# A change to a kernel

A Trainium2 kernel in Tile. Each change is traced through the code before it is run; then its result is given, and at the end why.

## The inputs

From the reference program:

~~~python
D_MODEL = 1024
BATCH = 1
SEQ = 256
DEPTH = 2
PLE_DIM = 256
HEAD_DIM = 64
DIFF_HEADS = 4
DIFF_QK = 2 * HEAD_DIM
DIFF_V = 2 * HEAD_DIM
FOX_HEADS = 4
FOX_DIM = HEAD_DIM
RET_HEADS = 4
RET_DIM = HEAD_DIM
WA = DIFF_HEADS * DIFF_V
WB = FOX_HEADS * FOX_DIM
WC = RET_HEADS * RET_DIM
MIX_WIDTH = WA + WB + WC
IN_SIZES = (DIFF_HEADS * DIFF_QK, DIFF_HEADS * DIFF_QK, WA, WB, WB, WB, FOX_HEADS, WC, WC, WC, WC)
IN_COLS = sum(IN_SIZES)
Q_BLOCK = 128
RET_CHUNK = 128
RET_THETA = 10000.0
D_FF_DENSE = 2816
N_EXPERTS = 8
TOP_K = 2
D_FF_EXPERT = 3584
N_DENSE = (DEPTH + 1) // 2
N_MOE = DEPTH // 2
EPS = 1e-6
NEG_INF = -1e30
kernel_name = "hymba_diff_fox_retnet_moe_trunk"
_drawn_inputs = setup_inputs
def setup_inputs(seed: int = 0) -> dict:
    key = jax.random.key(seed)
    ks = jax.random.split(key, 26)
    f32 = jnp.float32
    def nrm(k, shape, scale):
        return jax.random.normal(k, shape, f32) * scale
    def gain(k, shape):
        return 1.0 + 0.05 * jax.random.normal(k, shape, f32)
    return {
        "x": nrm(ks[0], (BATCH, SEQ, D_MODEL), 1.0),
        "p": nrm(ks[1], (DEPTH, BATCH, SEQ, PLE_DIM), 1.0),
        "norm_mix": gain(ks[2], (DEPTH, D_MODEL)),
        "w_in": nrm(ks[3], (DEPTH, D_MODEL, IN_COLS), D_MODEL ** -0.5),
        "b_forget": 3.0 + 0.5 * jax.random.normal(ks[4], (DEPTH, FOX_HEADS), f32),
        "lambda_q1": nrm(ks[5], (DEPTH, HEAD_DIM), 0.1),
        "lambda_k1": nrm(ks[6], (DEPTH, HEAD_DIM), 0.1),
        "lambda_q2": nrm(ks[7], (DEPTH, HEAD_DIM), 0.1),
        "lambda_k2": nrm(ks[8], (DEPTH, HEAD_DIM), 0.1),
        "diff_subln": gain(ks[9], (DEPTH, DIFF_V)),
        "ret_gn": gain(ks[10], (DEPTH, WC)),
        "w_out": nrm(ks[11], (DEPTH, MIX_WIDTH, D_MODEL), MIX_WIDTH ** -0.5),
        "norm_ffn": gain(ks[12], (DEPTH, D_MODEL)),
        "dense_w_gate": nrm(ks[13], (N_DENSE, D_MODEL, D_FF_DENSE), D_MODEL ** -0.5),
        "dense_w_up": nrm(ks[14], (N_DENSE, D_MODEL, D_FF_DENSE), D_MODEL ** -0.5),
        "dense_w_down": nrm(ks[15], (N_DENSE, D_FF_DENSE, D_MODEL), D_FF_DENSE ** -0.5),
        "router": nrm(ks[16], (N_MOE, D_MODEL, N_EXPERTS), D_MODEL ** -0.5),
        "moe_w_gate": nrm(ks[17], (N_MOE, N_EXPERTS, D_MODEL, D_FF_EXPERT), D_MODEL ** -0.5),
        "moe_w_up": nrm(ks[18], (N_MOE, N_EXPERTS, D_MODEL, D_FF_EXPERT), D_MODEL ** -0.5),
        "moe_w_down": nrm(ks[19], (N_MOE, N_EXPERTS, D_FF_EXPERT, D_MODEL), D_FF_EXPERT ** -0.5),
        "ple_norm": gain(ks[20], (DEPTH, D_MODEL)),
        "ple_gate": nrm(ks[21], (DEPTH, D_MODEL, D_MODEL), D_MODEL ** -0.5),
        "ple_proj": nrm(ks[22], (DEPTH, PLE_DIM, D_MODEL), PLE_DIM ** -0.5),
        "final_norm": gain(ks[23], (D_MODEL,)),
    }
def setup_inputs(seed=0):
    import zlib
    import numpy as np
    out = dict(_drawn_inputs(seed))
    spreads = {}
    factors = {'ple_norm': 4.411}
    for name, (base, spread) in spreads.items():
        noise = np.random.default_rng([zlib.crc32(name.encode()), seed]).standard_normal(out[name].shape)
        drawn = base * np.exp(spread * noise) if base else spread * noise
        out[name] = __import__('jax').numpy.asarray(drawn.astype(out[name].dtype))
    for name, factor in factors.items():
        out[name] = (out[name] * factor).astype(out[name].dtype)
    return out
~~~

## The kernel

This version passes the check below. Parts that the changes do not touch are left out, as marked.

~~~python
import math
from contextlib import ExitStack
import numpy as np
import concourse.bass as bass
import concourse.tile as tile
from concourse import mybir
from concourse.bass import ds
from concourse._compat import with_exitstack
FT = mybir.dt.float32
FR = mybir.dt.float32r
I32 = mybir.dt.int32
AF = mybir.ActivationFunctionType
OP = mybir.AluOpType
PSUM = bass.MemoryType.PSUM
D = 1024
S = 256
NT = 2
KD = D // 128
DEPTH = 2
PLE = 256
FD = 2816
FE = 3584
NE = 8
CAP = 128
EPS = 1e-6
NEG = -1e30
QA, KA, VA, QB, KB, VB, FB, QC, KC, VC, GC, END = 0, 512, 1024, 1536, 1792, 2048, 2304, 2308, 2564, 2820, 3076, 3332
_WIDTHS = [("ident", 128), ("mask", 384), ("tri", 128), ("cos", 256), ("sin", 256), ("decay", 4 * 256),
           ("slots", 128), ("below", 64), ("crow", 3), ("experts", 8)]
_AT = {}
# ... lines 31 to 34 left out
NCONST = _n
WMAX = 8 * 260
def _constants():
    c = np.zeros((128, NCONST), np.float32)
    def put(name, a):
        lo, hi = _AT[name]
        c[:, lo:hi] = np.asarray(a, np.float64).reshape(128, hi - lo)
# ... lines 42 to 76 left out
def hymba_trunk(ctx: ExitStack, tc: tile.TileContext, A: dict, out: bass.AP, stop=None, cap=CAP, dump=None):
    nc = tc.nc
    V, G, ACT, PE = nc.vector, nc.gpsimd, nc.scalar, nc.tensor
    pool = lambda name, bufs=1, **k: ctx.enter_context(tc.tile_pool(name=name, bufs=bufs, **k))
    scoped = lambda name, bufs=1, side="left": tc.tile_pool(name=name, bufs=bufs, side=side, reuse_waits="tile")
    cp = pool("consts")
    small = pool("small", 4)
    psum = pool("psum", 4, space=PSUM)
    gp = pool("gains", 1)
    def mmtile():
        return psum.tile([128, 512], FT, name="mm", tag="mm")
    def aux():
        return psum.tile([128, 512], FT, name="aux", tag="aux")
    h = cp.tile([128, NT, D], FT, name="h")
    ident = cp.tile([128, 128], FT, name="ident")
    mhalf = cp.tile([128, 8], FT, name="mhalf")
    G.memset(mhalf, -0.5)
    ones = cp.tile([128, 128], FT, name="ones")
    G.memset(ones, 1.0)
    C = {}
    def load(t, src):
        nc.sync.dma_start(t, src)
        return t
    def const(name, p):
        lo, hi = _AT[name]
        C[name] = load(p.tile([128, hi - lo], FT, name="c_" + name), A["consts"][:, lo:hi])
        return C[name]
    def bcast(row, n, p, name, **k):
        return load(p.tile([128, n], FT, name=name, **k),
                    bass.AP(tensor=row.tensor, offset=row.offset, ap=[[0, 128], [1, n]]))
    HALF = (slice(0, 512), slice(512, 1024))
    def load_x(t):
        for n in range(2):
            load(h[:, t, HALF[n]], A["x"][0, t * 128:(t + 1) * 128, HALF[n]])
    g_row = gp.tile([128, D], FT, name="gain")
    load(g_row[0:1], A["norm_mix"][0:1])
    load_x(0)
    load(ident, A["consts"][:, _AT["ident"][0]:_AT["ident"][1]])
    gain_0 = [aux() for n in range(2)]
    for n in range(2):
        PE.matmul(gain_0[n], ones[0:1], g_row[0:1, HALF[n]], start=True, stop=True)
    work = pool("work", 1)
    class Ring:
        def __init__(self, p, raw, parts):
            self.p, self.raw, self.parts = p, raw, parts
            self.more, self.n = None, 0
        def widen(self, p, raw):
            self.more, self.extra, self.n = p, raw, 0
        def fetch(self, src, nk, n, pieces=1):
            p, bufs = self.p, self.raw
            if self.more is not None:
                at, all_ = self.n % (self.raw + self.extra), self.raw + self.extra
                if (at + 1) * self.extra // all_ > at * self.extra // all_:
                    p, bufs = self.more, self.extra
                self.n += 1
            r = p.tile([128, WMAX], FT, name="raw", tag="raw", bufs=bufs)
            v = r[:, :nk * n].rearrange("p (k n) -> p k n", k=nk)
            w = src.rearrange("(k p) n -> p k n", p=128)
            for j in range(pieces):
                k = slice(j * nk // pieces, (j + 1) * nk // pieces)
                load(v[:, k], w[:, k])
            return v, nk, n
        def unit(self, src, nk=None, n=None):
            v, nk, n = self.fetch(src, nk, n) if not isinstance(src, tuple) else src
            m = nk // 2
            hs, ls = [], []
            for k in (slice(0, m), slice(m, nk)):
                hi, lo = (self.p.tile([128, WMAX // 2], FR, name=z, tag=z, bufs=self.parts)[:, :m * n]
                          .rearrange("p (k n) -> p k n", k=m) for z in ("whi", "wlo"))
                self.split = (ACT.copy(hi, v[:, k]),
                              V.tensor_tensor(lo, v[:, k], hi.bitcast(FT), op=OP.subtract))
                hs.append(hi)
                ls.append(lo)
            return hs, ls
    def mm(o, a, b, start, stop):
        return PE.matmul(o, a, b, start=start, stop=stop, skip_group_check=True)
    def steps(o, unit, ks, cut, x, r, x_first, start, stop):
        ks = list(ks)
        m = len(ks) // 2
        todo = []
        for z, (wh, wl) in enumerate(zip(*unit)):
            for w, xs in ((wh, x), (wl, x[:1])):
                for j in range(m):
                    for y in xs:
                        todo.append((cut(w, j), y[:, ks[z * m + j], r]))
        for n, (w, y) in enumerate(todo):
            a, b = (y, w) if x_first else (w, y)
            last = mm(o, a, b, start and n == 0, stop and n == len(todo) - 1)
        return last
    def tok_mm(o, x, ks, unit, n0, n, t, start, stop):
        r = slice(t * 128, (t + 1) * 128)
        return steps(o, unit, ks, lambda w, j: w[:, j, n0:n0 + n], x, r, True, start, stop)
    def col_mm(o, x, ks, unit, c0, start, stop):
        steps(o, unit, ks, lambda w, j: w[:, j, c0:c0 + 128], x, slice(0, S), False, start, stop)
    def split(hi, lo, src):
        ACT.copy(hi, src)
        V.tensor_tensor(lo, src, hi.bitcast(FT), op=OP.subtract)
    def rsqrt_mean(ss, n, scale=1.0):
        v = small.tile([128, 8], FT, name="rs_v")
        r = small.tile([128, 8], FT, name="rs_r")
        G.tensor_scalar(v[:, :n], ss, scale, EPS, op0=OP.mult, op1=OP.add)
        G.tensor_tensor(r[:, :n], v[:, :n], mhalf[:, :n], op=OP.pow)
        return r
    sums = {}
    def squares(t, n):
        if t not in sums:
            sums[t] = small.tile([128, 2], FT, name="rms_ss")
        sq = work.tile([128, 512], FT, name="sq")
        ACT.activation(sq, h[:, t, HALF[n]], AF.Square, accum_out=sums[t][:, n:n + 1])
    def add_h(t, n, a):
        V.tensor_tensor(h[:, t, HALF[n]], h[:, t, HALF[n]], a, op=OP.add)
        squares(t, n)
    def rms_scale(t):
        ss = sums.pop(t)
        tot = small.tile([128, 1], FT, name="rms_tot")
        G.tensor_tensor(tot, ss[:, 0:1], ss[:, 1:2], op=OP.add)
        return rsqrt_mean(tot, 1, 1.0 / D)
    def rms_rows(t, g, o, done=None):
        r = rms_scale(t)
        for n in range(2):
            gn = g[n] if isinstance(g, list) else g[:, HALF[n]]
            V.scalar_tensor_tensor(o[:, HALF[n]], h[:, t, HALF[n]], r[:, :1], gn, op0=OP.mult, op1=OP.mult)
            if done:
                done(n)
    def turn(src, x, t, k0=0, n=4):
        ps = aux()
        for j in range(n):
            PE.transpose(ps[:, j * 128:(j + 1) * 128], src[:, j * 128:(j + 1) * 128], ident)
        v = ps[:, :n * 128].rearrange("p (k n) -> p k n", k=n)
        r = slice(t * 128, (t + 1) * 128)
        split(x[0][:, k0:k0 + n, r], x[1][:, k0:k0 + n, r], v)
    def gain(row):
        return bcast(row, D, gp, "gain")
    def new_x(p):
        xh = p.tile([128, KD, S], FR, name="xh", tag="xh")
        xl = p.tile([128, KD, S], FR, name="xl", tag="xl")
        return xh, xl
    def norm_turned(p, xnp, g):
        x = new_x(p)
        for t in range(NT):
            xn = xnp.tile([128, D], FT, name="xn", tag="xn")
            rms_rows(t, g, xn, lambda n: turn(xn[:, HALF[n]], x, t, 4 * n))
        return x
    KS = (4, 6, 0, 2)
    def mixer(i, ring, xp, xnp, mp, wk, first=None):
# ... lines 222 to 225 left out
        K = {}
        def tok_chunks(*chunks):
# ... lines 228 to 237 left out
            for t in range(NT):
                for n, evict, us in work:
# ... lines 240 to 242 left out
                    evict(t, ps)
        def constants(c0):
            if c0 == QC:
                if i == 0:
                    const("tri", cp)
                K["crow"] = const("crow", mp)
                K["cos"], K["sin"] = const("cos", mp), const("sin", mp)
                K["mask"] = const("mask", mp)
                K["decay"] = const("decay", mp)
            elif c0 == VC:
                K["rgn"] = bcast(A["ret_gn"][i], 256, mp, "rgn")
                diff_lambda()
        def col_half(c0, o, half):
            u = ring.unit(win[:, c0 + half * 256:c0 + half * 256 + 256], 8, 256)
            for j in range(2):
                ps = mmtile()
                col_mm(ps[:, :S], x, range(8), u, j * 128, True, True)
                ACT.copy(o[:, 2 * half + j], ps[:, :S])
        otok = [xnp.tile([128, D], FT, name="xn", tag="xn") for t in range(NT)]
        def softmax_head(q, k, s, extra=None):
# ... lines 263 to 267 left out
            nz = wk.tile([128, 384], FT, name="nz")
            nm = small.tile([128, 2], FT, name="nm")
# ... lines 270 to 272 left out
            e = wk.tile([128, 384], FT, name="e", bufs=6)
# ... lines 274 to 277 left out
        def turn_w(w):
            ps = aux()
            for j in range(3):
                PE.transpose(ps[:, j * 128:(j + 1) * 128], w[:, j * 128:(j + 1) * 128], ident)
            wt = wk.tile([128, 384], FT, name="wt")
            ACT.copy(wt, ps[:, :384])
            return wt
        def av(o, wt, v, c0, n):
            c = slice(c0, c0 + n)
            mm(o[:, 0], wt[:, :128], v[:, 0, c], True, True)
            mm(o[:, 1], wt[:, 128:256], v[:, 0, c], True, False)
            mm(o[:, 1], wt[:, 256:], v[:, 1, c], False, True)
        va = mp.tile([128, NT, 512], FT, name="va")
        qa = mp.tile([128, 4, S], FT, name="qa")
        ka = mp.tile([128, 4, S], FT, name="ka")
        def diff_lambda():
            lq = mp.tile([128, 4, 64], FT, name="lq")
# ... lines 295 to 299 left out
            ls = small.tile([128, 2], FT, name="ls")
            le = small.tile([128, 2], FT, name="le")
            nlam = mp.tile([128, 1], FT, name="nlam")
            lj = wk.tile([128, 64], FT, name="lj", bufs=1)
# ... lines 304 to 309 left out
        def diff_scores(p):
            s = small.tile([128, 4], FT, name="ds")
# ... lines 312 to 323 left out
        def diff_out(p):
# ... lines 325 to 328 left out
            ss = small.tile([128, 2], FT, name="dss")
            for t in range(NT):
                sq = wk.tile([128, 128], FT, name="sq", bufs=1)
# ... lines 332 to 336 left out
        vb = mp.tile([128, NT, 256], FT, name="vb")
        fb = mp.tile([128, NT, 4], FT, name="fb")
        qkb = mp.tile([128, 4, S], FT, name="qkb")
        def vb_evict(t, ps):
            ACT.copy(vb[:, t], ps[:, :256])
            V.tensor_tensor(fb[:, t], ps[:, 256:260], bf, op=OP.add)
        def fox_rows():
            fz = small.tile([128, NT, 4], FT, name="fz", bufs=1)
            fe = small.tile([128, NT, 4], FT, name="fe", bufs=1)
# ... lines 346 to 351 left out
            sp = wk.tile([128, 2, NT, 4, 32], FT, name="rot_a", bufs=1)
# ... lines 353 to 357 left out
            for z in range(2):
# ... lines 359 to 364 left out
                rh = wk.tile([128, S], FR, name="row_h", bufs=1)
                row = mp.tile([128, S], FR, name=f"row{z}")
                ACT.copy(rh, ps[:, :S])
                rt = wk.tile([128, S], FT, name="row_t", bufs=1)
# ... lines 369 to 371 left out
        def fox_scores(hd):
            r = slice(64 * (hd % 2), 64 * (hd % 2) + 64)
            rr = slice(32 * hd, 32 * hd + 4)
            s = small.tile([128, 2], FT, name="fs", bufs=4)
            e = softmax_head(qkb[r, hd // 2], qkb[r, 2 + hd // 2], s, (K["row", 0][rr], K["row", 1][rr]))
            V.reciprocal(s, s)
            K["e", hd] = e, s
        def fox_out(hd):
            e, s = K.pop(("e", hd))
            wt = turn_w(e)
            ps = aux()
            o = ps[:, :128].rearrange("p (t n) -> p t n", t=NT)
            av(o, wt, vb, hd * 64, 64)
            for t in range(NT):
                V.tensor_scalar(otok[t][:, 512 + hd * 64:576 + hd * 64], o[:, t], s[:, t:t + 1], None, op0=OP.mult)
        qkc = mp.tile([128, 4, S], FT, name="qkc")
        vc = mp.tile([128, NT, 256], FT, name="vc")
        gc = mp.tile([128, NT, 256], FT, name="gc")
        oc = mp.tile([128, NT * 4, 64], FT, name="oc")
        def rotate(t, ps):
# ... lines 392 to 394 left out
            a = wk.tile([128, 2, 4, 64], FT, name="rot_a", bufs=1)
            b = wk.tile([128, 2, 4, 64], FT, name="rot_b", bufs=1)
# ... lines 397 to 408 left out
        def ret_scores(hd):
            dec = K["decay"].rearrange("p (h n) -> p h n", h=4)
            r = slice(64 * (hd % 2), 64 * (hd % 2) + 64)
            q, k = qkc[r, hd // 2], qkc[r, 2 + hd // 2]
            ps = aux()
            mm(ps[:, :256], k[:, :128], q, True, True)
            mm(ps[:, 256:384], k[:, 128:], q[:, 128:], True, True)
            at = wk.tile([128, 384], FT, name="at", bufs=4)
            V.tensor_tensor(at[:, :256], ps[:, :256], dec[:, hd], op=OP.mult)
            V.tensor_tensor(at[:, 256:], ps[:, 256:384], dec[:, hd, :128], op=OP.mult)
            K["at", hd] = at
        def ret_out():
# ... lines 421 to 425 left out
            mu = small.tile([128, 8], FT, name="mu", bufs=1)
# ... lines 427 to 429 left out
            sq = wk.tile([128, 2, 4, 64], FT, name="rot_b", bufs=1).rearrange("p w h d -> p (w h) d")
            ACT.activation(sq, oc, AF.Square)
            va8 = small.tile([128, 8], FT, name="va8", bufs=1)
# ... lines 433 to 438 left out
        def gc_evict(t, ps):
            ACT.activation(gc[:, t], ps[:, :256], AF.Silu)
# ... lines 441 to 470 left out
        tok_chunks((GC, 256, gc_evict))
        ox = new_x(xp)
        def turn_o(k):
            for t in range(NT):
                turn(otok[t][:, k * 128:(k + 2) * 128], ox, t, k, 2)
        turn_o(4)
        diff_out(2)
        turn_o(0)
        for t in range(NT):
            V.tensor_tensor(otok[t][:, 768:], oc[:, 4 * t:4 * t + 4].rearrange("p g n -> p (g n)"), gc[:, t],
                            op=OP.mult)
        turn_o(6)
# ... lines 483 to 485 left out
    def project_out(i, ring, ox, after=None, before=None):
        raws = [ring.fetch(A["w_out"][i][k * 128:(k + 2) * 128, :], 2, D) for k in KS]
        if before:
            before()
        y = [[mmtile() for n in range(2)] for t in range(NT)]
        for k, raw in zip(KS, raws):
            u = ring.unit(raw)
            for t in range(NT):
                for n in range(2):
                    tok_mm(y[t][n], ox, range(k, k + 2), u, n * 512, 512, t, k == KS[0], k == KS[-1])
                    if k == KS[-1]:
                        add_h(t, n, y[t][n])
                        if after:
                            after(t, n)
    def ple_turned(i, p):
        pt = p.tile([128, NT, 2 * PLE], FT, name="ptok", tag="xn")[:, :, :PLE]
        for t in range(NT):
            load(pt[:, t], A["p"][i, 0, t * 128:(t + 1) * 128, :])
        px = p.tile([128, 2, 2, S], FR, name="px", tag="xn")
        px = px[:, 0], px[:, 1]
        for t in range(NT):
            turn(pt[:, t], px, t, 0, 2)
        return px
    def ple_part(pp, px, u, t, n):
        ps = mmtile()
        last = tok_mm(ps, px, range(2), u, n * 512, 512, t, True, True)
        ACT.copy(pp[:, t, HALF[n]], ps)
        return last
    def ple_rows(pp, px, u):
        for t in range(NT):
            for n in range(2):
                ple_part(pp, px, u, t, n)
    def ple(i, ring, xp, xnp, pp, wk):
        g = gain(A["ple_norm"][i])
        x = norm_turned(xp, xnp, g)
        w = A["ple_gate"][i]
        for n in range(2):
            us = [ring.unit(w[kk * 512:(kk + 1) * 512, n * 512:(n + 1) * 512], 4, 512) for kk in range(2)]
            for t in range(NT):
                ps = mmtile()
                for kk in range(2):
                    tok_mm(ps, x, range(4 * kk, 4 * kk + 4), us[kk], 0, 512, t, kk == 0, kk == 1)
                c = slice(n * 512, (n + 1) * 512)
                sg = wk.tile([128, 512], FT, name="ple_sg")
                ACT.activation(sg, ps, AF.Sigmoid)
                V.tensor_tensor(sg, sg, pp[:, t, c], op=OP.mult)
                add_h(t, n, sg)
    def dense(ring, xp, xnp, fp, between):
        g = gain(A["norm_ffn"][0])
        x = norm_turned(xp, xnp, g)
        wg, wu, wd = A["dense_w_gate"][0], A["dense_w_up"][0], A["dense_w_down"][0]
        y = [[aux() for n in range(2)] for t in range(NT)]
        NF = FD // 256
        prev = None
        def down(f, hx):
            u = ring.unit(wd[f * 256:(f + 1) * 256, :], 2, D)
            for t in range(NT):
                for n in range(2):
                    tok_mm(y[t][n], hx, range(2), u, n * 512, 512, t, f == 0, f == NF - 1)
                    if f == NF - 1:
                        add_h(t, n, y[t][n])
        for f in range(NF):
            c = slice(f * 256, (f + 1) * 256)
            ps = [mmtile() for j in range(2)]
            us = [ring.unit(w[:, c], 8, 256) for w in (wg, wu)]
            hx = (fp.tile([128, 2, S], FR, name="hh"), fp.tile([128, 2, S], FR, name="hl"))
            if f == 0:
                for t in range(NT):
                    for z in range(2):
                        tok_mm(ps[t][:, z * 256:(z + 1) * 256], x, range(8), us[z], 0, 256, t, True, True)
            else:
                for z in range(2):
                    for j in range(2):
                        col_mm(ps[j][:, z * 256:(z + 1) * 256], x, range(8), us[z], j * 128, True, True)
            for j in range(2):
                sg = fp.tile([128, S], FT, name="sg")
                ACT.activation(sg, ps[j][:, :256], AF.Silu)
                V.tensor_tensor(sg, sg, ps[j][:, 256:], op=OP.mult)
                if f == 0:
                    turn(sg, hx, j, 0, 2)
                else:
                    split(hx[0][:, j], hx[1][:, j], sg)
            if f > 0:
                down(f - 1, prev)
            prev = hx
        down(NF - 1, prev)
        between()
    def routing(ep, logits, g, below, fill):
        below = below.rearrange("p (e j) -> p e j", e=NE)
        xrow = ep.tile([128, NT, D], FT, name="xrow", bufs=1)
        lg = ep.tile([128, NT, NE], FT, name="lg", bufs=1)
        rank = ep.tile([128, NT, NE], FT, name="rank", bufs=1)
        sel = ep.tile([128, NT, NE], FT, name="sel", bufs=1)
        gate = ep.tile([128, NT, NE], FT, name="gate", bufs=1)
        slot = ep.tile([128, NT, NE], FT, name="slot", bufs=1)
        s1 = ep.tile([128, 4], FT, name="s1", bufs=1)
        rs = ep.tile([128, NT], FT, name="rs", bufs=1)
        def row(t, n):
            V.tensor_tensor(xrow[:, t, HALF[n]], h[:, t, HALF[n]], g[:, HALF[n]], op=OP.mult)
        for t in range(NT):
            l = lg[:, t]
            V.tensor_copy(l, logits[t][:, :NE])
            G.tensor_copy(rs[:, t:t + 1], rms_scale(t)[:, :1])
            cmp = ep.tile([128, 2, NE, NE], FT, name="cmp", bufs=2)
            lj = l[:, None, :].to_broadcast([128, NE, NE])
            li = l[:, :, None].to_broadcast([128, NE, NE])
            V.tensor_tensor(cmp[:, 0], lj, li, op=OP.is_gt)
            V.tensor_tensor(cmp[:, 1], lj, li, op=OP.is_equal)
            V.tensor_tensor(cmp[:, 1], cmp[:, 1], below, op=OP.mult)
            V.tensor_tensor(cmp[:, 0], cmp[:, 0], cmp[:, 1], op=OP.add)
            V.tensor_reduce(rank[:, t], cmp[:, 0], axis=mybir.AxisListType.X, op=OP.add)
            V.tensor_scalar(sel[:, t], rank[:, t], 2.0, None, op0=OP.is_lt)
            if t == 0:
                row(0, 0)
                row(0, 1)
                row(1, 0)
        row(1, 1)
        fill()
        ps = aux()
        tri = C["tri"]
        mm(ps[:, :NE], tri, sel[:, 0], True, True)
        mm(ps[:, NE:2 * NE], ones, sel[:, 0], True, False)
        mm(ps[:, NE:2 * NE], tri, sel[:, 1], False, True)
        mm(ps[:, 2 * NE:3 * NE], ones, sel[:, 0], True, False)
        mm(ps[:, 2 * NE:3 * NE], ones, sel[:, 1], False, True)
        for t in range(NT):
            V.tensor_tensor(slot[:, t], sel[:, t], ps[:, t * NE:(t + 1) * NE], op=OP.mult)
        V.tensor_scalar(slot, slot, -1.0, None, op0=OP.add)
        def gates():
            for t in range(NT):
                V.tensor_scalar(lg[:, t], lg[:, t], rs[:, t:t + 1], None, op0=OP.mult)
                V.tensor_reduce(s1[:, t:t + 1], lg[:, t], axis=mybir.AxisListType.X, op=OP.max, negate=True)
                ex = ep.tile([128, NE], FT, name="ex", bufs=2)
                ACT.activation(ex, lg[:, t], AF.Exp, bias=s1[:, t:t + 1])
                V.scalar_tensor_tensor(ex, ex, 1.0, sel[:, t], op0=OP.mult, op1=OP.mult,
                                       accum_out=s1[:, 2 + t:3 + t])
                V.reciprocal(s1[:, 2 + t:3 + t], s1[:, 2 + t:3 + t])
                V.tensor_scalar(gate[:, t], ex, s1[:, 2 + t:3 + t], None, op0=OP.mult)
        cmax = ep.tile([128, 1], FT, name="cmax", bufs=1)
        cmax_i = ep.tile([1, 1], I32, name="cmax_i", bufs=1)
        V.tensor_reduce(cmax, ps[:, 2 * NE:3 * NE], axis=mybir.AxisListType.X, op=OP.max)
        V.tensor_copy(cmax_i, cmax[0:1])
        return xrow, slot, gate, rs, cmax_i, gates
    def moe(ring, ep, slots, experts, routed, ready):
        xrow, slot, gate, rs, cmax_i, gates = routed
        wg, wu, wd = A["moe_w_gate"][0], A["moe_w_up"][0], A["moe_w_down"][0]
        NF = FE // 512
        def rows(w, e, r0, n, c):
            if isinstance(e, int):
                return w[e, r0:r0 + n, c]
            return w[ds(e, 1), r0:r0 + n, c].rearrange("o r c -> (o r) c")
        todo = []
        def step():
            if todo:
                todo.pop(0)()
        class Job:
            def __init__(self, e, col, n, gcol, last=False):
                self.e, self.col, self.n, self.gcol, self.last = e, col, n, gcol, last
                self.y = None
            def prepare(self):
                pe = ep.tile([128, NT, 128], FT, name="pe")
                self.xg = (ep.tile([128, KD, 128], FR, name="xgh"), ep.tile([128, KD, 128], FR, name="xgl"))
                self.pt = ep.tile([128, NT, 128], FR, name="pt")
                self.rs = ep.tile([128, 1], FT, name="rs_slot")
                def choose():
                    for t in range(NT):
                        if self.n < 128:
                            V.memset(pe[:, t, self.n:], 0.0)
                        V.tensor_scalar(pe[:, t, :self.n], slots[:, :self.n], self.col(t), None, op0=OP.is_equal)
                def gather(k0):
                    ps = aux()
                    for j in range(4):
                        k = k0 + j
                        for t in range(NT):
                            mm(ps[:, j * 128:(j + 1) * 128], xrow[:, t, k * 128:(k + 1) * 128], pe[:, t],
                               t == 0, t == NT - 1)
                    split(self.xg[0][:, k0:k0 + 4], self.xg[1][:, k0:k0 + 4], ps.rearrange("p (k n) -> p k n", k=4))
                def back():
                    ps = aux()
                    for t in range(NT):
                        PE.transpose(ps[:, t * 128:(t + 1) * 128], pe[:, t], ident)
                    for t in range(NT):
                        mm(ps[:, 256:257], pe[:, t], rs[:, t:t + 1], t == 0, t == NT - 1)
                    ACT.copy(self.pt, ps[:, :256].rearrange("p (t n) -> p t n", t=NT))
                    ACT.copy(self.rs, ps[:, 256:257])
                return [choose, lambda: gather(0), lambda: gather(4), back]
            def project(self, w, f):
                ps = mmtile()
                for kk in range(2):
                    u = (ready.pop(0) if ready else
                         ring.unit(rows(w, self.e, kk * 512, 512, slice(f * 512, (f + 1) * 512)), 4, 512))
                    tok_mm(ps, self.xg, range(4 * kk, 4 * kk + 4), u, 0, 512, 0, kk == 0, kk == 1)
                    step()
                return ps
            def down_units(self, f):
                return [ring.unit(rows(wd, self.e, f * 512 + kk * 256, 256, slice(0, D)), 2, D) for kk in range(2)]
            def down(self, f, hx, us):
                if f == 0:
                    self.y = [aux() for n in range(2)]
                for kk, n in ((0, 0), (0, 1), (1, 0), (1, 1)) if f < NF - 1 else ((0, 0), (1, 0), (0, 1), (1, 1)):
                    tok_mm(self.y[n], (hx[0][:, 2 * kk:2 * kk + 2], hx[1][:, 2 * kk:2 * kk + 2]), range(2), us[kk],
                           n * 512, 512, 0, f == 0 and kk == 0, f == NF - 1 and kk == 1)
                if f == NF - 1:
                    self.scatter()
            def scatter(self):
                yx = (ep.tile([128, D], FR, name="yxh", tag="yxh", bufs=1),
                      ep.tile([128, D], FR, name="yxl", tag="yxl", bufs=1))
                for n in range(2):
                    split(yx[0][:, HALF[n]], yx[1][:, HALF[n]], self.y[n])
                def add(t, n):
                    ps = aux()
                    for z in range(2):
                        mm(ps, self.pt[:, t], yx[z][:, HALF[n]], z == 0, z == 1)
                    V.scalar_tensor_tensor(h[:, t, HALF[n]], ps, self.gcol(t), h[:, t, HALF[n]], op0=OP.mult,
                                           op1=OP.add)
                    if self.last:
                        squares(t, n)
                for t in range(NT):
                    for n in range(2):
                        todo.append(lambda t=t, n=n: add(t, n))
        def run(jobs, between=None):
            steps = jobs[0].prepare()
            for s in steps[:3]:
                s()
            todo.append(steps[3])
            if between:
                between()
            cuts = [(n, f) for n in range(len(jobs)) for f in range(NF)]
            back = None
            for cut in cuts + [None]:
                if cut:
                    job, f = jobs[cut[0]], cut[1]
                    ps = job.project(wg, f)
                if back:
                    pt = aux()
                    for j in range(4):
                        PE.transpose(pt[:, j * 128:(j + 1) * 128], back[2][:, j * 128:(j + 1) * 128], ident)
                if cut:
                    pu = job.project(wu, f)
                    sg = ep.tile([128, 512], FT, name="sg")
                    with tc.issue_after(ring.split[0].ins):
                        ACT.activation(sg, ps, AF.Silu, scale=job.rs)
                if back:
                    hx = (ep.tile([128, 4, 128], FR, name="hxh"), ep.tile([128, 4, 128], FR, name="hxl"))
                    with tc.issue_after(ring.split[0].ins), tc.issue_after(ring.split[1].ins):
                        split(hx[0], hx[1], pt.rearrange("p (k n) -> p k n", k=4))
                    us = back[0].down_units(back[1])
                if cut:
                    with tc.issue_after(ring.split[1].ins):
                        V.scalar_tensor_tensor(sg, pu, job.rs, sg, op0=OP.mult, op1=OP.mult)
                if back:
                    back[0].down(back[1], hx, us)
                if cut:
                    back = (job, f, sg)
                    if f == NF - 3 and cut[0] + 1 < len(jobs):
                        todo.extend(jobs[cut[0] + 1].prepare())
            while todo:
                step()
        ei = ep.tile([128, 1], FT, name="ei", bufs=1)
        hot = ep.tile([128, NE], FT, name="hot", bufs=1)
        se = ep.tile([128, NT, 2], FT, name="se", bufs=1)
        def overflow():
            V.memset(ei, 0.0)
            n_max = nc.values_load(cmax_i[0:1, 0:1], min_val=0, max_val=S)
            with tc.If(n_max > cap):
                with tc.For_i(0, NE, 1) as e:
                    V.tensor_scalar(hot, experts, ei, None, op0=OP.is_equal)
                    V.tensor_scalar(ei, ei, 1.0, None, op0=OP.add)
                    for t in range(NT):
                        for z, src in ((0, slot), (1, gate)):
                            hj = ep.tile([128, NE], FT, name="hj", bufs=2)
                            V.scalar_tensor_tensor(hj, hot, 1.0, src[:, t], op0=OP.mult, op1=OP.mult,
                                                   accum_out=se[:, t, z:z + 1])
                    for s0 in range(cap, S, 128):
                        sc = ep.tile([128, NT], FT, name="sc", bufs=2)
                        V.tensor_scalar(sc, se[:, :, 0], float(-s0), None, op0=OP.add)
                        run([Job(e, lambda t: sc[:, t:t + 1], min(128, S - s0), lambda t: se[:, t, 1:2])])
                for t in range(NT):
                    for n in range(2):
                        squares(t, n)
        run([Job(e, lambda t, e=e: slot[:, t, e:e + 1], cap, lambda t, e=e: gate[:, t, e:e + 1], e == NE - 1)
             for e in range(NE)], lambda: todo.append(gates))
        overflow()
    def store():
        for t in range(NT):
            nc.sync.dma_start(out[0, t * 128:(t + 1) * 128, :], h[:, t])
    ring = Ring(pool("ring"), 4, 6)
    stack = ctx.enter_context(ExitStack())
    load_x(1)
    first = ring.fetch(A["w_in"][0][:, VB:VB + 260], 8, 260, 2)
    for t in range(NT):
        for n in range(2):
            squares(t, n)
    def scaled_router():
        g = gain(A["norm_ffn"][1])
        rt = load(cp.tile([128, KD, NE], FT, name="router"), A["router"][0].rearrange("(k p) e -> p k e", p=128))
        gc = load(small.tile([128, KD], FT, name="gcol", bufs=1), A["norm_ffn"][1].rearrange("(k p) -> p k", p=128))
        V.tensor_tensor(rt, rt, gc[:, :, None].to_broadcast([128, KD, NE]), op=OP.mult)
        return g, rt
    with scoped("xt", 2, "right") as xp, scoped("xn", 2, "right") as xnp:
        with scoped("mix0") as mp, scoped("mixw0", 2) as wk:
            ox = mixer(0, ring, xp, xnp, mp, wk, first)
            project_out(0, ring, ox)
        if stop == "mix0":
            return store()
        with scoped("ffn", 2) as fp, scoped("ple0") as pl:
            pp = pl.tile([128, NT, D], FT, name="pp")
            dense(ring, xp, xnp, fp, lambda: ple_rows(pp, ple_turned(0, xnp), ring.unit(A["ple_proj"][0], 2, D)))
            if stop == "ffn0":
                return store()
            ple(0, ring, xp, xnp, pp, fp)
            if stop == "ple0":
                return store()
        with scoped("mix1") as mp, scoped("mixw1", 2) as wk:
            ox = mixer(1, ring, xp, xnp, mp, wk)
            hT = g1 = rg = None
            def prepare_route():
                nonlocal hT, g1, rg
                hT = xp.tile([128, KD, S], FT, name="hT", tag="xh")
                g1, rg = scaled_router()
            logits = [None, None]
            def turn_h(t, n):
                ps = aux()
                for j in range(4):
                    k = 4 * n + j
                    PE.transpose(ps[:, j * 128:(j + 1) * 128], h[:, t, k * 128:(k + 1) * 128], ident)
                r = slice(t * 128, (t + 1) * 128)
                return ACT.copy(hT[:, 4 * n:4 * n + 4, r], ps.rearrange("p (k n) -> p k n", k=4))
            def score(t, n):
                if n == 0:
                    logits[t] = aux()
                for k in range(4 * n, 4 * n + 4):
                    mm(logits[t][:, :NE], hT[:, k, t * 128:(t + 1) * 128], rg[:, k], k == 0, k == KD - 1)
            def after(t, n):
                if (t, n) != (1, 1):
                    turn_h(t, n)
                if (t, n) == (1, 0):
                    score(0, 0)
                    score(0, 1)
# ... lines 825 to 829 left out
        ring.widen(rp, 6)
        slots, below, experts = [const(n, pl) for n in ("slots", "below", "experts")]
        pp = pl.tile([128, NT, D], FT, name="pp")
        with tc.high_priority(60):
            px = ple_turned(1, xnp)
        unit = ring.unit(A["ple_proj"][1], 2, D)
        first = ring.unit(A["moe_w_gate"][0, 0, :512, :512], 4, 512)
        with tc.issue_after(ple_part(pp, px, unit, 0, 0).ins):
            turned = turn_h(1, 1)
            score(1, 0)
            score(1, 1)
        def fill():
            ple_part(pp, px, unit, 0, 1)
            ple_part(pp, px, unit, 1, 0)
            ple_part(pp, px, unit, 1, 1)
        routed = routing(pl, logits, g1, below, fill)
    with scoped("moe", 2, "right") as ep:
        moe(ring, ep, slots, experts, routed, [first])
    if stop == "moe":
        return store()
    with scoped("xt1", 1, "right") as xp, scoped("xn1", 2, "right") as xnp:
        ple(1, ring, xp, xnp, pp, xnp)
        g = gain(A["final_norm"])
        for t in range(NT):
            o = xnp.tile([128, D], FT, name="xn", tag="xn")
            rms_rows(t, g, o, lambda n: nc.sync.dma_start(out[0, t * 128:(t + 1) * 128, HALF[n]], o[:, HALF[n]]))
    stack.close()
_INS = ['x', 'p', 'norm_mix', 'w_in', 'b_forget', 'lambda_q1', 'lambda_k1', 'lambda_q2', 'lambda_k2', 'diff_subln',
        'ret_gn', 'w_out', 'norm_ffn', 'dense_w_gate', 'dense_w_up', 'dense_w_down', 'router', 'moe_w_gate',
        'moe_w_up', 'moe_w_down', 'ple_norm', 'ple_gate', 'ple_proj', 'final_norm']
_OUTS = [((1, S, D), 'float32')]
def kernel(**inputs):
    import concourse.bacc as _bacc
    from concourse.bass_utils import run_bass_kernel_spmd as _run
    nc = _bacc.Bacc("TRN2", target_bir_lowering=False, num_devices=1)
    arrays, aps = {}, {}
    for name in _INS + ["consts"]:
        a = _constants() if name == "consts" else np.ascontiguousarray(inputs[name])
        arrays[f"in_{name}_dram"] = a
        aps[name] = nc.dram_tensor(f"in_{name}_dram", a.shape, mybir.dt.from_np(a.dtype), kind="ExternalInput").ap()
    shape, dtype = _OUTS[0]
    o = nc.dram_tensor("out_0_dram", shape, mybir.dt.from_np(np.dtype(dtype)), kind="ExternalOutput").ap()
# ... lines 872 to 876 left out
~~~

## The check

Each version is built for the chip and then run in the instruction-level simulator with its race detector on. The run must end, and the outputs must be finite and agree with the reference within bounds. A version can fail by a data race, a semaphore race, a deadlock, NaN or inf, wrong values, a read of memory that it has not written, or a refusal by the build. The simulator fills memory that was never written with NaN and refuses most reads of bytes that still belong to an earlier tile. Tile gives a tile its slot at its first write; tiles of one tag take their slots in the order in which the code first writes them, while other ready work may be reordered; a deadlock over slots is found when the kernel is built.

## Change 1, to the kernel above

~~~diff
--- before.py
+++ after.py
@@ -122,9 +122,11 @@
             self.more, self.n = None, 0
         def widen(self, p, raw):
             self.more, self.extra, self.n = p, raw, 0
-        def fetch(self, src, nk, n, pieces=1):
+        def fetch(self, src, nk, n, pieces=1, extra=False):
             p, bufs = self.p, self.raw
-            if self.more is not None:
+            if extra:
+                p, bufs = self.more, self.extra
+            elif self.more is not None:
                 at, all_ = self.n % (self.raw + self.extra), self.raw + self.extra
                 if (at + 1) * self.extra // all_ > at * self.extra // all_:
                     p, bufs = self.more, self.extra
@@ -136,15 +138,22 @@
                 k = slice(j * nk // pieces, (j + 1) * nk // pieces)
                 load(v[:, k], w[:, k])
             return v, nk, n
-        def unit(self, src, nk=None, n=None):
+        def unit(self, src, nk=None, n=None, scale=None):
             v, nk, n = self.fetch(src, nk, n) if not isinstance(src, tuple) else src
             m = nk // 2
             hs, ls = [], []
             for k in (slice(0, m), slice(m, nk)):
                 hi, lo = (self.p.tile([128, WMAX // 2], FR, name=z, tag=z, bufs=self.parts)[:, :m * n]
                           .rearrange("p (k n) -> p k n", k=m) for z in ("whi", "wlo"))
-                self.split = (ACT.copy(hi, v[:, k]),
-                              V.tensor_tensor(lo, v[:, k], hi.bitcast(FT), op=OP.subtract))
+                if scale is None:
+                    self.split = (ACT.copy(hi, v[:, k]),
+                                  V.tensor_tensor(lo, v[:, k], hi.bitcast(FT), op=OP.subtract))
+                else:
+                    for j in range(m):
+                        f = scale[:, k.start + j:k.start + j + 1]
+                        ACT.activation(hi[:, j], v[:, k.start + j], AF.Copy, scale=f)
+                        V.scalar_tensor_tensor(lo[:, j], v[:, k.start + j], f, hi[:, j].bitcast(FT), op0=OP.mult,
+                                               op1=OP.subtract)
                 hs.append(hi)
                 ls.append(lo)
             return hs, ls
@@ -178,19 +187,20 @@
         G.tensor_tensor(r[:, :n], v[:, :n], mhalf[:, :n], op=OP.pow)
         return r
     sums = {}
-    def squares(t, n):
-        if t not in sums:
-            sums[t] = small.tile([128, 2], FT, name="rms_ss")
+    def squares(t, c):
+        ss = small.tile([128, 1], FT, name="rms_ss", bufs=8)
         sq = work.tile([128, 512], FT, name="sq")
-        ACT.activation(sq, h[:, t, HALF[n]], AF.Square, accum_out=sums[t][:, n:n + 1])
-    def add_h(t, n, a):
-        V.tensor_tensor(h[:, t, HALF[n]], h[:, t, HALF[n]], a, op=OP.add)
-        squares(t, n)
+        ACT.activation(sq[:, :c.stop - c.start], h[:, t, c], AF.Square, accum_out=ss)
+        if t in sums:
+            tot = small.tile([128, 1], FT, name="rms_tot")
+            G.tensor_tensor(tot, sums[t], ss, op=OP.add)
+            ss = tot
+        sums[t] = ss
+    def add_h(t, c, a):
+        V.tensor_tensor(h[:, t, c], h[:, t, c], a, op=OP.add)
+        squares(t, c)
     def rms_scale(t):
-        ss = sums.pop(t)
-        tot = small.tile([128, 1], FT, name="rms_tot")
-        G.tensor_tensor(tot, ss[:, 0:1], ss[:, 1:2], op=OP.add)
-        return rsqrt_mean(tot, 1, 1.0 / D)
+        return rsqrt_mean(sums.pop(t), 1, 1.0 / D)
     def rms_rows(t, g, o, done=None):
         r = rms_scale(t)
         for n in range(2):
@@ -494,7 +504,7 @@
                 for n in range(2):
                     tok_mm(y[t][n], ox, range(k, k + 2), u, n * 512, 512, t, k == KS[0], k == KS[-1])
                     if k == KS[-1]:
-                        add_h(t, n, y[t][n])
+                        add_h(t, HALF[n], y[t][n])
                         if after:
                             after(t, n)
     def ple_turned(i, p):
@@ -515,21 +525,34 @@
         for t in range(NT):
             for n in range(2):
                 ple_part(pp, px, u, t, n)
-    def ple(i, ring, xp, xnp, pp, wk):
-        g = gain(A["ple_norm"][i])
-        x = norm_turned(xp, xnp, g)
+    def ple_gate(i, ring, extra=False):
+        g = load(small.tile([128, KD], FT, name="gcol", bufs=2), A["ple_norm"][i].rearrange("(k p) -> p k", p=128))
         w = A["ple_gate"][i]
+        raws = [[ring.fetch(w[kk * 512:(kk + 1) * 512, n * 512:(n + 1) * 512], 4, 512, extra=extra)
+                 for kk in range(2)] for n in range(2)]
+        return lambda n, kk: ring.unit(raws[n][kk], scale=g[:, 4 * kk:4 * kk + 4])
+    def ple(xp, pp, wk, gate, ready, done=None):
+        x = new_x(xp)
+        r = []
+        for t in range(NT):
+            for n in range(2):
+                turn(h[:, t, HALF[n]], x, t, 4 * n)
+            r.append(rms_scale(t))
         for n in range(2):
-            us = [ring.unit(w[kk * 512:(kk + 1) * 512, n * 512:(n + 1) * 512], 4, 512) for kk in range(2)]
+            us = [ready.pop(0) if ready else gate(n, kk) for kk in range(2)]
             for t in range(NT):
-                ps = mmtile()
-                for kk in range(2):
-                    tok_mm(ps, x, range(4 * kk, 4 * kk + 4), us[kk], 0, 512, t, kk == 0, kk == 1)
-                c = slice(n * 512, (n + 1) * 512)
-                sg = wk.tile([128, 512], FT, name="ple_sg")
-                ACT.activation(sg, ps, AF.Sigmoid)
-                V.tensor_tensor(sg, sg, pp[:, t, c], op=OP.mult)
-                add_h(t, n, sg)
+                w = 256 if done and n == t == 1 else 512
+                for c0 in range(n * 512, (n + 1) * 512, w):
+                    c = slice(c0, c0 + w)
+                    ps = mmtile()[:, :w]
+                    for kk in range(2):
+                        tok_mm(ps, x, range(4 * kk, 4 * kk + 4), us[kk], c0 - n * 512, w, t, kk == 0, kk == 1)
+                    sg = wk.tile([128, 512], FT, name="ple_sg")[:, :w]
+                    ACT.activation(sg, ps, AF.Sigmoid, scale=r[t][:, :1])
+                    V.tensor_tensor(sg, sg, pp[:, t, c], op=OP.mult)
+                    add_h(t, c, sg)
+                if done:
+                    done(t, n)
     def dense(ring, xp, xnp, fp, between):
         g = gain(A["norm_ffn"][0])
         x = norm_turned(xp, xnp, g)
@@ -543,7 +566,7 @@
                 for n in range(2):
                     tok_mm(y[t][n], hx, range(2), u, n * 512, 512, t, f == 0, f == NF - 1)
                     if f == NF - 1:
-                        add_h(t, n, y[t][n])
+                        add_h(t, HALF[n], y[t][n])
         for f in range(NF):
             c = slice(f * 256, (f + 1) * 256)
             ps = [mmtile() for j in range(2)]
@@ -626,7 +649,7 @@
         V.tensor_reduce(cmax, ps[:, 2 * NE:3 * NE], axis=mybir.AxisListType.X, op=OP.max)
         V.tensor_copy(cmax_i, cmax[0:1])
         return xrow, slot, gate, rs, cmax_i, gates
-    def moe(ring, ep, slots, experts, routed, ready):
+    def moe(ring, ep, slots, experts, routed, ready, before_overflow):
         xrow, slot, gate, rs, cmax_i, gates = routed
         wg, wu, wd = A["moe_w_gate"][0], A["moe_w_up"][0], A["moe_w_down"][0]
         NF = FE // 512
@@ -699,7 +722,7 @@
                     V.scalar_tensor_tensor(h[:, t, HALF[n]], ps, self.gcol(t), h[:, t, HALF[n]], op0=OP.mult,
                                            op1=OP.add)
                     if self.last:
-                        squares(t, n)
+                        squares(t, HALF[n])
                 for t in range(NT):
                     for n in range(2):
                         todo.append(lambda t=t, n=n: add(t, n))
@@ -762,9 +785,10 @@
                         run([Job(e, lambda t: sc[:, t:t + 1], min(128, S - s0), lambda t: se[:, t, 1:2])])
                 for t in range(NT):
                     for n in range(2):
-                        squares(t, n)
+                        squares(t, HALF[n])
         run([Job(e, lambda t, e=e: slot[:, t, e:e + 1], cap, lambda t, e=e: gate[:, t, e:e + 1], e == NE - 1)
              for e in range(NE)], lambda: todo.append(gates))
+        before_overflow()
         overflow()
     def store():
         for t in range(NT):
@@ -775,11 +799,11 @@
     first = ring.fetch(A["w_in"][0][:, VB:VB + 260], 8, 260, 2)
     for t in range(NT):
         for n in range(2):
-            squares(t, n)
+            squares(t, HALF[n])
     def scaled_router():
         g = gain(A["norm_ffn"][1])
         rt = load(cp.tile([128, KD, NE], FT, name="router"), A["router"][0].rearrange("(k p) e -> p k e", p=128))
-        gc = load(small.tile([128, KD], FT, name="gcol", bufs=1), A["norm_ffn"][1].rearrange("(k p) -> p k", p=128))
+        gc = load(small.tile([128, KD], FT, name="gcol", bufs=2), A["norm_ffn"][1].rearrange("(k p) -> p k", p=128))
         V.tensor_tensor(rt, rt, gc[:, :, None].to_broadcast([128, KD, NE]), op=OP.mult)
         return g, rt
     with scoped("xt", 2, "right") as xp, scoped("xn", 2, "right") as xnp:
@@ -791,9 +815,10 @@
         with scoped("ffn", 2) as fp, scoped("ple0") as pl:
             pp = pl.tile([128, NT, D], FT, name="pp")
             dense(ring, xp, xnp, fp, lambda: ple_rows(pp, ple_turned(0, xnp), ring.unit(A["ple_proj"][0], 2, D)))
+            gate = ple_gate(0, ring)
             if stop == "ffn0":
                 return store()
-            ple(0, ring, xp, xnp, pp, fp)
+            ple(xp, pp, fp, gate, [])
             if stop == "ple0":
                 return store()
         with scoped("mix1") as mp, scoped("mixw1", 2) as wk:
@@ -843,16 +868,28 @@
             ple_part(pp, px, unit, 1, 0)
             ple_part(pp, px, unit, 1, 1)
         routed = routing(pl, logits, g1, below, fill)
+    units = []
+    def ahead():
+        ring.gate = ple_gate(1, ring, True)
+        units.append(ring.gate(0, 0))
     with scoped("moe", 2, "right") as ep:
-        moe(ring, ep, slots, experts, routed, [first])
+        moe(ring, ep, slots, experts, routed, [first], ahead)
     if stop == "moe":
         return store()
     with scoped("xt1", 1, "right") as xp, scoped("xn1", 2, "right") as xnp:
-        ple(1, ring, xp, xnp, pp, xnp)
         g = gain(A["final_norm"])
-        for t in range(NT):
-            o = xnp.tile([128, D], FT, name="xn", tag="xn")
-            rms_rows(t, g, o, lambda n: nc.sync.dma_start(out[0, t * 128:(t + 1) * 128, HALF[n]], o[:, HALF[n]]))
+        o = [xnp.tile([128, D], FT, name="xn", tag="xn") for t in range(NT)]
+        def finish(t, n):
+            if n == 0:
+                V.tensor_tensor(o[t][:, HALF[0]], h[:, t, HALF[0]], g[:, HALF[0]], op=OP.mult)
+                return
+            r = rms_scale(t)
+            ACT.activation(o[t][:, HALF[0]], o[t][:, HALF[0]], AF.Copy, scale=r[:, :1])
+            V.scalar_tensor_tensor(o[t][:, HALF[1]], h[:, t, HALF[1]], r[:, :1], g[:, HALF[1]], op0=OP.mult,
+                                   op1=OP.mult)
+            for z in range(2):
+                nc.sync.dma_start(out[0, t * 128:(t + 1) * 128, HALF[z]], o[t][:, HALF[z]])
+        ple(xp, pp, xnp, ring.gate, units, finish)
     stack.close()
 _INS = ['x', 'p', 'norm_mix', 'w_in', 'b_forget', 'lambda_q1', 'lambda_k1', 'lambda_q2', 'lambda_k2', 'diff_subln',
         'ret_gn', 'w_out', 'norm_ffn', 'dense_w_gate', 'dense_w_up', 'dense_w_down', 'router', 'moe_w_gate',
~~~

### Trace

1. The diff, hunk by hunk.
 - `fetch` gains `extra`, which takes the tile from `self.more` (tag "raw", `self.extra` slots) without moving `self.n`.
 - `unit` gains `scale`: hi and lo come from `v * f` with a `[128, 1]` column; tags "whi" and "wlo" stay.
 - `squares(t, c)` writes a fresh "rms_ss" `[128, 1]` (8 slots). If `sums[t]` exists, it adds the two into a fresh "rms_tot" (4 slots) and rebinds `sums[t]`. `rms_scale` passes `sums.pop(t)` to `rsqrt_mean`.
 - `project_out`, `dense`, the scatter, `overflow` and the start pass `HALF[n]`.
 - `ple_gate` loads "gcol" (2 slots) and fetches four raws. `ple` transposes `h` itself and applies r in the Sigmoid; a last piece can be 256 wide.
 - `moe` calls `before_overflow()` ahead of `overflow()`; `ahead` fetches the layer-1 gate and makes one unit.
 - `finish` scales, multiplies by the final gain and stores.

2. `fetch` with `extra`. Is `self.more` set? `ring.widen(rp, 6)` runs before `moe`, so it is. `ahead` takes four of the six raw slots of `rp`, and the unit for (0, 0) reads one of them before the overflow. Three stay held over the overflow body and three are free. Could the body starve? With free slots handed out from a free pool, a fetch needs one free slot, so three suffice. Where `rp` is opened lies in left-out lines; the passing code fetched from it in `ple(1, ...)`, so it lives that long.

3. "whi" and "wlo", 6 slots each. The unit made by `ahead` holds two of each through the overflow body. `down_units` makes two units, so four of each; 2 + 4 = 6. A `project` unit takes two, and its matmuls precede `down_units` in the code. Enough slots.

4. The scaled unit. For kk = 1, `g[:, 4:8]` is passed, and `scale[:, k.start + j]` runs over columns 0, 1 then 2, 3 of it. Raw row k of that block holds gate rows 512 + 128k + p, and "gcol" column 4 + k holds gain 128(4 + k) + p. These match. hi is Copy of `v * f` and lo is `v * f - hi`, a ScalarE scale operand and a VectorE pointer scalar, both `[128, 1]` float32 in SBUF. The Trainium skill allows scale as a per-partition pointer and a `[P, 1]` scalar for VectorE. Both legal.

5. `ring.split` is not set by a scaled unit. Who reads it? Only `run`, after a `project`, which makes an unscaled unit first or uses `first`, itself unscaled. No stale handle matters.

6. "gcol": `ple_gate(0)`, `scaled_router`, `ple_gate(1)`, two slots; the third takes the first's slot, whose last reader is the layer-0 unit for (1, 1). Closed. `ple_gate(0)` takes all four raw slots while `self.more` is None, and its units drain them before another fetch. Closed.

7. `ple`. The two "rs_r" tiles in `r` are held through it; `finish` calls `rms_scale` twice more, making four of four slots. Pulling r out is sound: sigmoid(r · (h·g)W) equals the old form. `mmtile()[:, :w]` with w = 256 starts its own group per tile, so no bank is shared. `h` is transposed into x before `add_h` writes it, with tracked dependencies. PSUM stays at 4 "mm" + 4 "aux" = 8 banks. `finish` reads `o[t]` half 0, written at n = 0, and the sums popped at n = 1 cover 512 + 512, or 512 + 256 + 256. Sound.

8. `squares` in the ordinary places. At the start, t = 0: n = 0 binds a "rms_ss"; n = 1 adds into a "rms_tot". `rms_scale` pops it. The same holds in `project_out`, `dense` and layer-0 `ple`. At most two "rms_ss" tiles wait per t, of eight. Correct totals.

9. `squares` round `moe`. `routing` pops both entries through `rms_scale(t)`. The last job's `add` calls `squares(t, HALF[n])` for (0,0), (0,1), (1,0), (1,1), so `sums[0]` and `sums[1]` are full totals, written unconditionally. `while todo: step()` ends inside `run`, before `overflow()`.

10. Question: what does `overflow` do to those entries? Inside `with tc.If(n_max > cap):`, after the loop, it calls `squares(t, HALF[n])` four times. The Python runs at build time, whichever way the branch goes. `t in sums` is true. So for t = 0, n = 0 it traces a new "rms_ss", then `G.tensor_tensor(tot, sums[t], ss)` into a new "rms_tot", and `sums[0]` is rebound to it; n = 1 does that once more. t = 1 likewise. All four new "rms_tot" tiles have their only write inside the If.

11. The replaced code, for contrast: `if t not in sums` was false there, so `accum_out=sums[t][:, n:n + 1]` overwrote the same tile the last job had filled. Branch taken or not, that tile held valid sums. The diff removes that property.

12. Who reads the new tiles? `ple(xp, pp, xnp, ring.gate, units, finish)` calls `rms_scale(t)`, which pops the last "rms_tot" and reads it in `G.tensor_scalar(v[:, :n], ss, scale, EPS, ...)` outside the If. Nothing else writes it.

13. Is the branch taken? `cap=CAP=128`, and `cmax_i` is the largest expert load. 256 tokens with top 2 of 8 give 512 picks, 64 per expert on average. The router is a random normal draw, so a load above 128 is very unlikely. The branch is skipped at run time.

14. Skipped: the final "rms_tot" of each t is never written. If the four slots go round in turn, with the last job's totals at k and k + 1, the overflow tiles are k + 2 to k + 5. The tile for t = 0 is k + 3, in the slot of k - 1, the layer-1 mixer's total for t = 1; the tile for t = 1 is k + 5, in the slot of k + 1. Those bytes hold an earlier tile's data, and the simulator refuses such a read.

15. If the branch were taken, the total would be the old sum plus the new one, about double: wrong by a factor near √2 in r, a finite wrong value. If the refusal did not trigger in step 14, t = 0 would use another token block's stale sum, also finite and wrong.

16. Ranking. No earlier failure was found in space, slots, operands or banks. The read in step 12 is certain on every schedule with the branch skipped, and is met at layer-1 `ple`. The expected failure is a read of a tile not written, its slot still belonging to an earlier "rms_tot"; wrong values are the second possibility.

Verdict before the run: it reads memory that it has not written, or goes out of bounds (chance of passing: 4 in 100).

### Result

The version deadlocked.

~~~text
DeadlockException: Deadlock detected!
Tile whi_14068 (needed by I-14011, BassTileConditionalBlock from kernel.py::773) is waiting for a slot of tag 'whi' (without tag= or offset=, a tile's tag is its name) of pool 'ring' (bufs=6); only 2 of that tag's slots are held (by whi_13984, whi_13990), but this control-flow block can't start until as many are free as its body uses.
If the tiles on a line above must be live at the same time, raise bufs= for their tag or give some of them another tag.
  line 909, in kernel: with tile.TileContext(nc) as tc:
~~~

## Trying a fix

The message puts `whi_14068` inside a conditional block that cannot start: `whi_13984` and `whi_13990` hold 2 of 6 slots, leaving four. They are likely the halves made by `units.append(ring.gate(0, 0))`, read only by `ple` afterwards. The body makes 42 units, 84 "whi" tiles, and wants more than four slots free at its start, not merely per step, so trace steps 2 and 3 undercount. "wlo" matches. Its fetches also go through `self.more`, where three gate raws stay held. Four new "rms_tot" beside two held totals exceed four slots too, and step 14's skipped write remains. The repair must keep held tiles out of the body's tags: the early unit fits the two spare "raw" slots of `rp`, the body fetches from `ring` alone, and `overflow` updates the existing total.

~~~diff
--- before.py
+++ after.py
@@ -139,11 +139,15 @@
                 load(v[:, k], w[:, k])
             return v, nk, n
-        def unit(self, src, nk=None, n=None, scale=None):
+        def unit(self, src, nk=None, n=None, scale=None, extra=False):
             v, nk, n = self.fetch(src, nk, n) if not isinstance(src, tuple) else src
             m = nk // 2
             hs, ls = [], []
             for k in (slice(0, m), slice(m, nk)):
-                hi, lo = (self.p.tile([128, WMAX // 2], FR, name=z, tag=z, bufs=self.parts)[:, :m * n]
-                          .rearrange("p (k n) -> p k n", k=m) for z in ("whi", "wlo"))
+                if extra:
+                    both = self.more.tile([128, WMAX], FR, name="raw", tag="raw", bufs=self.extra)
+                    hi, lo = (both[:, z * m * n:(z + 1) * m * n].rearrange("p (k n) -> p k n", k=m) for z in range(2))
+                else:
+                    hi, lo = (self.p.tile([128, WMAX // 2], FR, name=z, tag=z, bufs=self.parts)[:, :m * n]
+                              .rearrange("p (k n) -> p k n", k=m) for z in ("whi", "wlo"))
                 if scale is None:
                     self.split = (ACT.copy(hi, v[:, k]),
@@ -188,10 +192,11 @@
         return r
     sums = {}
-    def squares(t, c):
+    def squares(t, c, tot=None):
         ss = small.tile([128, 1], FT, name="rms_ss", bufs=8)
         sq = work.tile([128, 512], FT, name="sq")
         ACT.activation(sq[:, :c.stop - c.start], h[:, t, c], AF.Square, accum_out=ss)
         if t in sums:
-            tot = small.tile([128, 1], FT, name="rms_tot")
+            if tot is None:
+                tot = small.tile([128, 1], FT, name="rms_tot")
             G.tensor_tensor(tot, sums[t], ss, op=OP.add)
             ss = tot
@@ -531,5 +536,5 @@
         raws = [[ring.fetch(w[kk * 512:(kk + 1) * 512, n * 512:(n + 1) * 512], 4, 512, extra=extra)
                  for kk in range(2)] for n in range(2)]
-        return lambda n, kk: ring.unit(raws[n][kk], scale=g[:, 4 * kk:4 * kk + 4])
+        return lambda n, kk, extra=False: ring.unit(raws[n][kk], scale=g[:, 4 * kk:4 * kk + 4], extra=extra)
     def ple(xp, pp, wk, gate, ready, done=None):
         x = new_x(xp)
@@ -785,6 +790,7 @@
                         run([Job(e, lambda t: sc[:, t:t + 1], min(128, S - s0), lambda t: se[:, t, 1:2])])
                 for t in range(NT):
-                    for n in range(2):
-                        squares(t, HALF[n])
+                    tot = sums.pop(t)
+                    squares(t, HALF[0])
+                    squares(t, HALF[1], tot)
         run([Job(e, lambda t, e=e: slot[:, t, e:e + 1], cap, lambda t, e=e: gate[:, t, e:e + 1], e == NE - 1)
              for e in range(NE)], lambda: todo.append(gates))
@@ -872,5 +878,6 @@
     def ahead():
         ring.gate = ple_gate(1, ring, True)
-        units.append(ring.gate(0, 0))
+        units.append(ring.gate(0, 0, True))
+        ring.more = None
     with scoped("moe", 2, "right") as ep:
         moe(ring, ep, slots, experts, routed, [first], ahead)
~~~

The early unit now takes two "raw" slots beside four gate raws, exactly the six of `rp`, each holding 2048 of 2080 columns. The conditional body uses neither that pool nor "rms_tot", and finds all "whi" and "wlo" slots free. Both branches leave a written total, without doubling. No pool grows. The risks are the float32r view of a "raw" slot, another tile held across the block in left-out code, and a later fault in the rewritten `ple`. Chance of passing: 82 in 100.

The patched version passed the check.

The run confirms that the patched version builds and passes; it was not run on a chip. The patch cures the fault and keeps the early unit and all four early fetches. The early unit's halves are the only tiles made before the block that it takes out of the tags "whi" and "wlo", so they were the two that the message names. It gives up the `rp` raw slots for the overflow body, which draws on `ring`'s four. The `ring.more = None` line and the `squares` edit were not tested alone, and the skipped branch is likely the one exercised. The words that the body uses no "rms_tot" hold only for new slots: the body takes none, but it does write the "rms_tot" tile that already holds the total.

## Why change 1 failed

A block under `tc.If` is scheduled as one unit, and the message gives its rule for a tag whose held tiles the body does not use, as here: as many slots must be free at its start as its body uses. Here the tiles held wait for `ple`, which turns the `h` that the block writes, so neither side can go first. Before the change, `ple(1, ...)` fetched and split its gate only after the block, so no ring tile spanned it.

On a chip. The build stops while the instructions are being ordered, so no program exists and nothing reaches a chip.

The trace in hindsight. Step 3 went wrong at "Enough slots". Its "2 + 4 = 6" counts the tiles live at one moment inside the body, as in straight-line code. Step 2 has the same error in "three suffice"; by the message's rule its held raws would likely stop the block as well, which was not run alone. Step 16's claim of no earlier failure in slots falls with both.

Steps 10 to 12 and 14 to 15 describe a second fault, "rms_tot" tiles written only inside the branch and read after it. The deadlock came first, so its outcome was not run. Step 14 also lets the four new tiles go round the four slots inside the block; the two totals still held at its start would likely leave too few slots for that. The patched version writes the sum of both halves into the tile that already holds the last job's total, so a skipped branch leaves a written value and a taken one leaves no doubled sum.

To carry over. When tiles made ahead of a control-flow block, and not used in it, are still held at its start, count for each of their tags the slots that the whole body uses, and require that many free at the start, not just enough for the body's peak. The count is of slots, not tiles, so it is at most the tag's `bufs`: the kernel before the change passes with 84 "whi" tiles in the body and six slots.
